# A change to a kernel

A Trainium2 kernel in Tile for eight cores. Each change is traced through the code before it is run; then its result is given, and at the end why.

## The inputs

From the reference program:

~~~python
D_MODEL = 1024
BATCH = 1
SEQ = 512
DEPTH = 2
GRID_W = 64
N_MEM = 256
HEAD_DIM = 64
NA_HEADS = 6
NA_KH = 8
NA_KW = 16
DIL_PAIRS = ((128, 1), (512, 4), (2048, 16))
DIL_HEADS_PER_GROUP = 2
DIL_HEADS = 6
MEM_HEADS = 4
D_A = 384
D_B = 384
D_B_OUT = 128
D_M = 256
N_BRANCH = 3
D_IN = 3 * D_A + 3 * D_B + D_M + N_BRANCH * D_MODEL
D_FF = 2816
CONV_W = 3
Q_BLOCK = 128
RMS_EPS = 1e-6
NEG_INF = -1e30
kernel_name = 'hybrid_na_dilated_mem_encoder'
_drawn_inputs = setup_float32
def setup_float32(seed: int = 0) -> dict:
    key = jax.random.key(0)
    ks = jax.random.split(key, 20)
    f32 = jnp.float32
    def nrm(k, shape, scale):
        return jax.random.normal(k, shape, f32) * scale
    def gain(k, shape):
        return 1.0 + 0.05 * jax.random.normal(k, shape, f32)
    return {
        'x': nrm(ks[0], (BATCH, SEQ, D_MODEL), 1.0),
        'mem': nrm(ks[1], (BATCH, N_MEM, D_MODEL), 1.0),
        'mem_norm_g': gain(ks[2], (D_MODEL,)),
        'g_pre_mix': gain(ks[3], (DEPTH, D_MODEL)),
        'w_in': nrm(ks[4], (DEPTH, D_MODEL, D_IN), D_MODEL ** -0.5),
        'rpb_na': nrm(ks[5], (DEPTH, NA_HEADS, 2 * NA_KH - 1, 2 * NA_KW - 1), 0.5),
        'w_mem_kv': nrm(ks[6], (DEPTH, D_MODEL, 2 * D_M), D_MODEL ** -0.5),
        'b_gate': nrm(ks[7], (DEPTH, N_BRANCH, D_MODEL), 0.1),
        'w_br_a': nrm(ks[8], (DEPTH, D_A, D_MODEL), D_A ** -0.5),
        'w_br_b': nrm(ks[9], (DEPTH, D_B_OUT, D_MODEL), D_B_OUT ** -0.5),
        'w_br_m': nrm(ks[10], (DEPTH, D_M, D_MODEL), D_M ** -0.5),
        'w_out': nrm(ks[11], (DEPTH, D_MODEL, D_MODEL), D_MODEL ** -0.5),
        'g_post_mix': gain(ks[12], (DEPTH, D_MODEL)),
        'g_pre_ffn': gain(ks[13], (DEPTH, D_MODEL)),
        'w_up': nrm(ks[14], (DEPTH, D_MODEL, 2 * D_FF), D_MODEL ** -0.5),
        'conv_w': nrm(ks[15], (DEPTH, CONV_W, 2 * D_FF), CONV_W ** -0.5),
        'conv_b': nrm(ks[16], (DEPTH, 2 * D_FF), 0.02),
        'w_down': nrm(ks[17], (DEPTH, D_FF, D_MODEL), D_FF ** -0.5),
        'g_post_ffn': gain(ks[18], (DEPTH, D_MODEL)),
    }
def setup_float32(seed=0):
    import zlib
    import numpy as np
    out = dict(_drawn_inputs(seed))
    spreads = {}
    factors = {}
    for name, (base, spread) in spreads.items():
        noise = np.random.default_rng([zlib.crc32(name.encode()), seed]).standard_normal(out[name].shape)
        drawn = base * np.exp(spread * noise) if base else spread * noise
        out[name] = __import__('jax').numpy.asarray(drawn.astype(out[name].dtype))
    for name, factor in factors.items():
        out[name] = (out[name] * factor).astype(out[name].dtype)
    return out
def setup_inputs():
    return {k: jnp.asarray(v).astype(jnp.bfloat16) for k, v in setup_float32(0).items()}
~~~

## The kernel

This version passes the check below. Parts that the changes do not touch are left out, as marked.

~~~python
import ml_dtypes
import numpy as np
import concourse.bass as bass
from concourse import mybir
BF = mybir.dt.bfloat16
F32 = mybir.dt.float32
ACTF = mybir.ActivationFunctionType
ALU = mybir.AluOpType
D = 1024
S = 512
EPS = 1e-6
NEG = -1e30
# ... lines 13 to 15 left out
LNEXP = "natural_log_exp_and_others"
EXPTANH = "exp_and_others"
GELU = "gelu_apprx_tanh_and_others"
def input_shard_spec():
    return {"x": (None, ("core_a", "core_b", "hbm"), None)}
def _tables():
    p = np.arange(128)
    a = (p // 64)[:, None, None]
    cq = (p % 64)[:, None, None]
    dr = np.arange(15)[None, :, None]
    ck = np.arange(64)[None, None, :]
    v = (64 * (dr - 7 - a) + ck - cq).astype(np.float32)
    dist = np.abs(v)
    mask = np.zeros((8, 128, 15, 64), np.float32)
    cs = np.clip(cq - 8, 0, 48)
    na = np.where((ck >= cs) & (ck < cs + 16), 0.0, NEG) + np.zeros_like(v)
    mask[0:3] = na
    for g, dil in enumerate((1, 4, 16)):
        ok = (dist <= 64 * dil) & (np.mod(dist, dil) == 0)
        mask[3 + g] = np.where(ok, 0.0, NEG)
    pc = np.zeros((8, 128, 8), np.float32)
    pc[0:6, :, 0] = 1.0
    pc[6:8, :, 1] = 1.0
    for g in range(3):
        for h in range(2):
            pc[3 + g, :, 2 + h] = -(2.0 ** (-8.0 * (2 * g + h + 1) / 6.0))
    pc[0:3, :, 4] = 1.0
    em = np.zeros((8, 2, 128), np.float32)
    for r in range(8):
        em[r, r // 4, (r % 2) * 64:(r % 2) * 64 + 64] = 1.0
    bf = ml_dtypes.bfloat16
    return mask.reshape(8 * 128, 960).astype(bf), pc.reshape(8 * 128, 8), em.reshape(8, 256).astype(bf)
def kernel(tc, ins, outs):
    nc = tc.nc
    mask_np, pc_np, em_np = _tables()
    mask_d = nc.inline_tensor(mask_np, name="masktab")
    pc_d = nc.inline_tensor(pc_np, name="pctab")
    em_d = nc.inline_tensor(em_np, name="emtab")
    id_d = nc.inline_tensor(np.eye(128).astype(ml_dtypes.bfloat16), name="idtab")
    from contextlib import ExitStack
    with ExitStack() as es:
        wp = es.enter_context(tc.sbuf_pool(name="wp", bufs=1))
# ... lines 58 to 70 stand in the diff
        def behind(ins, before, why):
            tc.add_manual_dep(ins.ins, before.ins.name, mybir.DependencyInfo(mybir.DependencyClass.NoSync, mybir.DependencyReason.DATA), reason=why)
        loads = []
        def ld(out, in_):
            d = nc.sync.dma_start(out=out, in_=in_)
            if loads:
                behind(d, loads[-1], "load order")
            loads.append(d)
            return d
        def act(*args, **kw):
            a = nc.scalar.activation(*args, **kw)
            if tables:
                behind(a, tables[-1], "table")
            acts.append(a)
        def table(name):
            t = nc.scalar.preload_act_table_set(name)
            for a in acts:
                behind(t, a, "table")
            if tables and not acts:
                behind(t, tables[-1], "table")
            acts.clear()
            tables.append(t)
        v3 = lambda t: t.rearrange("p (k t) -> p k t", t=64)
        table(LNEXP)
        x_sb = cp.tile([64, D], BF, name="x_sb")
        ld(x_sb[:], ins["x"][0, :, :])
        idb = cp.tile([128, 128], BF, name="idb")
        nc.scalar.dma_start(out=idb[:], in_=id_d[:, :])
        vec1 = cp.tile([128, 128], BF, name="vec1")
        nc.gpsimd.memset(vec1[:], 0.0)
        vrows = {"g_pre_mix": 0, "g_post_mix": 16, "g_pre_ffn": 32, "g_post_ffn": 48, "mem_norm_g": 64}
        nc.scalar.dma_start(out=vec1[0:16, :], in_=ins["g_pre_mix"][:, :].rearrange("l (k c) -> (l k) c", c=128))
        pid = nc.sync.partition_id()
# ... lines 104 to 109 stand in the diff
        def load_qkv(l, after=None):
            t = wp.tile([128, 3, 8, 128], BF, name="wqkv")
            if after is not None:
                after(t[0:1, 0, 0, 0:1])
            for i in range(3):
                ld(t[:, i, :, :], ins["w_in"][l, :, bass.ds(qcol + i * 384, 128)].rearrange("(k p) c -> p k c", p=128))
            wqkv[l] = t
        def load_gates(l):
            t = wp.tile([128, 8, 384], BF, name="wg")
            ld(t[:], ins["w_in"][l, :, bass.ds(pid * 384 + 2560, 384)].rearrange("(k p) c -> p k c", p=128))
            wg[l] = t
        def load_mid(l, after):
            t = wp.tile([128, 6, D], BF, name="wbr")
            after(t[0:1, 0, 0:1])
            ld(t[:, 0:3, :], ins["w_br_a"][l, :, :].rearrange("(k p) c -> p k c", p=128))
            ld(t[:, 3, :], ins["w_br_b"][l, :, :])
            ld(t[:, 4:6, :], ins["w_br_m"][l, :, :].rearrange("(k p) c -> p k c", p=128))
            wbr[l] = t
            t = wp.tile([128, 8, D], BF, name="wout")
            for j in range(4):
                ld(t[:, 2 * j:2 * j + 2, :], ins["w_out"][l, 256 * j:256 * j + 256, :].rearrange("(k p) c -> p k c", p=128))
            wout[l] = t
        def load_ffn(l, after):
            t = wp.tile([128, 2, 8, FC], BF, name="wup")
            after(t[0:1, 0, 0, 0:1])
            for half in range(2):
                ld(t[:, half, :, :], ins["w_up"][l, :, bass.ds(pid * FC + half * FF, FC)].rearrange("(k p) c -> p k c", p=128))
            wup[l] = t
            t = wp.tile([128, 3, D], BF, name="wdn")
            for j in range(3):
# ... lines 140 to 171 stand in the diff
        nc.vector.memset(ones[:], 1.0)
        vi = wp.tile([128, 960], mybir.dt.int32, name="wup")
        nc.gpsimd.iota(vi[:], [[1, 960]], base=-448, channel_multiplier=-1)
        def gexpand(ncols, rows, name, src):
            t = cp.tile([128, ncols, 64], BF, name=name)
            nc.vector.tensor_copy(t[:], src[:, rows:rows + ncols].unsqueeze(2).to_broadcast([128, ncols, 64]))
            return t
        gps = ttile()
        nc.tensor.transpose(gps[:, 0:16], vec1[0:16, :], idb[0:16, 0:16])
        gx = {}
# ... lines 182 to 187 stand in the diff
                h = a2.tile([128, KC * 64], BF, name="h")
                make_h(c, h)
                hs.append(h)
                ev.append(ap.tile([128, KC, 512], BF, name=f"ev{c}"))
            with tc.collective(replica_groups=GROUPS, shared_outs=[e[:] for e in ev], sems=2) as cc:
                incs = [cc.remote_dma_broadcast_einops(ev[c][:], v3(hs[c][:]), remote_sem=cc.sems[c], repeat="R p k t -> S p k (R t)") for c in range(2)]
# ... lines 194 to 200 stand in the diff
        act(junk[:], x_sb[:], ACTF.Square, accum_out=sx[:])
        act(sx[:], sx[:], ACTF.Ln, bias=eps[0:64, :], scale=1.0 / D)
        act(sx[:], sx[:], ACTF.Exp, scale=-0.5)
        xs = cp.tile([64, D], BF, name="xs")
        nc.vector.tensor_scalar(xs[:], x_sb[:], sx[:], None, op0=ALU.mult)
        xps = ttile()
        for k in range(8):
            nc.tensor.transpose(xps[:, k * 64:(k + 1) * 64], xs[:, k * 128:(k + 1) * 128], idb[0:64, 0:64])
# ... lines 209 to 217 stand in the diff
        cb = ins["conv_b"][:, :].rearrange("l (h c) -> (l h) c", h=2)
        for k in range(3):
# ... lines 220 to 239 stand in the diff
        for a in range(2):
            mj = cp.tile([128, D], BF, name="mj")
            act(mj[:], mem_sb[:, a, :], ACTF.Square, accum_out=ms[:, a:a + 1])
        act(ms[:], ms[:], ACTF.Ln, bias=eps[:], scale=1.0 / D)
        act(ms[:], ms[:], ACTF.Exp, scale=-0.5)
        mgp = ttile()
        nc.tensor.transpose(mgp[:, 0:128], vec1[:], idb[:])
        mgv = cp.tile([128, 8], F32, name="mgv")
        nc.vector.tensor_copy(mgv[:], mgp[:, 64:72])
        for a in range(2):
            nc.vector.tensor_scalar(mn[:, a, :], mem_sb[:, a, :], ms[:, a:a + 1], None, op0=ALU.mult)
            mp = ttile()
            for k in range(8):
                nc.tensor.transpose(mp[:, k * 128:(k + 1) * 128], mn[:, a, k * 128:(k + 1) * 128], idb[:])
            nc.vector.tensor_tensor(memT[:, :, a * 128:(a + 1) * 128], mp[:].rearrange("p (k t) -> p k t", t=128),
                                    mgv[:].unsqueeze(2).to_broadcast([128, 8, 128]), op=ALU.mult)
        kTm, vm = {}, {}
        def mem_kv(l):
            kTm[l] = cp.tile([128, 2, 256], BF, name="kTm")
            ps = ptile(pt)
            for k in range(8):
                nc.tensor.matmul(ps[:, 0:256], lhsT=wmkv[l][:, 0, k, :], rhs=memT[:, k, :], start=(k == 0), stop=(k == 7))
            nc.vector.tensor_scalar(kTm[l][:], ps[:, 0:256].unsqueeze(1).to_broadcast([128, 2, 256]), pc[:, 1:2], None, op0=ALU.mult)
            vm[l] = cp.tile([128, 2, 256], BF, name="vm")
            ps = ptile(pt)
            for a in range(2):
                for k in range(8):
                    nc.tensor.matmul(ps[:, a * 128:(a + 1) * 128], lhsT=memT[:, k, a * 128:(a + 1) * 128], rhs=wmkv[l][:, 1, k, :], start=(k == 0), stop=(k == 7))
            nc.vector.tensor_scalar(vm[l][:], ps[:, 0:256].unsqueeze(1).to_broadcast([128, 2, 256]), pc[:, 1:2], None, op0=ALU.mult)
        bias = cp.tile([128, 2, 960], F32, name="bias")
        alb = cp.tile([128, 2, 960], F32, name="alb")
        dist = wp.tile([128, 960], F32, name="wdn")
        nc.vector.scalar_tensor_tensor(dist[:], vi[:], -1.0, vi[:], op0=ALU.mult, op1=ALU.max)
        def make_bias(l):
            for h in range(2):
# ... lines 275 to 281 stand in the diff
        vec = cp.tile([128, 128], F32, name="vec")
        nc.vector.tensor_copy(vec[:], vps[:, 0:128])
        hb = cp.tile([128, 6], F32, name="hb")
        nc.vector.tensor_scalar(hb[:], vec[:, 72:78], 0.5, None, op0=ALU.mult)
        load_mid(0, lambda r: nc.gpsimd.tensor_copy(r, vec[0:1, 0:1]))
        for nm in ("g_post_mix", "g_pre_ffn", "g_post_ffn"):
# ... lines 288 to 336 stand in the diff
            for c in range(2):
# ... lines 338 to 356 stand in the diff
            def scores(t):
                out = []
                for h in range(2):
                    hp = slice(64 * h, 64 * h + 64)
                    ps = ptile(pm)
                    nc.tensor.matmul(ps[:], lhsT=qT[hp, t * 128:(t + 1) * 128], rhs=kT[hp, :], start=True, stop=True)
# ... lines 363 to 411 stand in the diff
            with tc.collective(replica_groups=GROUPS, shared_outs=[gr[:], mr[:], orv[:]], sems=3) as cc:
                i1 = cc.remote_dma_broadcast_einops(mr[:], mds[:].rearrange("p (s t) -> p s t", t=64), remote_sem=cc.sems[1], rearrange="R p S f -> S p R f")
                i2 = cc.remote_dma_broadcast_einops(orv[:], oT[:].rearrange("p (s t) -> p s t", t=64), remote_sem=cc.sems[2], rearrange="R p S f -> S p R f")
                i0 = cc.remote_dma_broadcast_einops(gr[:].rearrange("p r j t -> p r (j t)"), gs[:].rearrange("p r j t -> p r (j t)"), remote_sem=cc.sems[0], rearrange="R p S f -> S p R f")
                cc.wait_inc(cc.sems[1], i1, acquire=[mr[:]])
# ... lines 417 to 423 stand in the diff
                nc.tensor.matmul(mdp[:, i * 192:(i + 1) * 192], lhsT=emb[:, i * 128:(i + 1) * 128], rhs=mr[:, 3:6, :], start=True, stop=True)
            mdv = ap.tile([128, 384], F32, name="mdv")
            nc.vector.tensor_copy(mdv[:], mdp[:, 0:384])
            mm = lambda g: mdv[:, 64 * g:64 * g + 64]
            mx = ap.tile([128, 64], F32, name="mx")
            nc.vector.tensor_tensor(mx[:], mm(0), mm(1), op=ALU.max)
            nc.vector.tensor_tensor(mx[:], mx[:], mm(2), op=ALU.max)
            ew = ap.tile([128, 3, 64], F32, name="ew")
            nc.vector.tensor_tensor(ew[:], v3(mdv[:, 0:192]), bc(mx, 3), op=ALU.subtract)
            act(ew[:], ew[:], ACTF.Exp)
            table(LNEXP)
            nc.vector.tensor_tensor(ew[:], ew[:], v3(mdv[:, 192:384]), op=ALU.mult)
            sw = ap.tile([128, 64], F32, name="sw")
            nc.vector.tensor_tensor(sw[:], ew[:, 0, :], ew[:, 1, :], op=ALU.add)
            nc.vector.tensor_tensor(sw[:], sw[:], ew[:, 2, :], op=ALU.add)
            nc.vector.reciprocal(sw[:], sw[:])
            ob = ap.tile([128, 3, 64], F32, name="ob")
            nc.vector.tensor_tensor(ob[:], ew[:], orv[:, 3:6, :], op=ALU.mult)
            nc.vector.tensor_tensor(ob[:, 0, :], ob[:, 0, :], ob[:, 1, :], op=ALU.add)
            nc.vector.tensor_tensor(ob[:, 0, :], ob[:, 0, :], ob[:, 2, :], op=ALU.add)
            od = ap.tile([128, 64], BF, name="od")
            nc.vector.tensor_tensor(od[:], ob[:, 0, :], sw[:], op=ALU.mult)
            srcs = {0: [(k, orv[:, k, :]) for k in range(3)], 2: [(4, orv[:, 6, :]), (5, orv[:, 7, :])], 1: [(3, od[:])]}
            mg = ap.tile([128, 512], BF, name="mg")
            brp = {b: ptile(pm) for b in (0, 2, 1)}
            for c in range(2):
                cs = slice(c * 256, (c + 1) * 256)
                parts = []
                for b in (0, 2, 1):
                    ks = srcs[b]
                    ps = brp[b]
                    for i, (kt, r) in enumerate(ks):
                        for n in range(4 * c, 4 * c + 4):
                            nc.tensor.matmul(ps[:, n * 64:(n + 1) * 64], lhsT=wbr[l][:, kt, n * 128:(n + 1) * 128], rhs=r,
                                             start=(c == 0 and i == 0 and n == 0), stop=(i == len(ks) - 1), skip_group_check=True)
                    g = gr[:].rearrange("p r j t -> p (r j) t")[:, 8 * b + 4 * c:8 * b + 4 * c + 4, :]
                    m = ap.tile([128, 256], BF, name=f"m{b}{c}")
                    nc.vector.tensor_tensor(v3(m[:]), v3(ps[:, cs]), g, op=ALU.mult)
# ... lines 462 to 477 stand in the diff
            fs = []
            for j in range(3):
                n = 128 if j < 2 else 96
                us = []
                pss = [ptile(pm) for _ in range(2)]
                for c, half in ((0, 0), (0, 1), (1, 0), (1, 1)) if j == 0 else ((0, 0), (1, 0), (0, 1), (1, 1)):
                    if True:
                        for k in range(c * KC, (c + 1) * KC):
                            nc.tensor.matmul(pss[half][0:n, :], lhsT=wup[l][:, half, k, j * 128:j * 128 + n], rhs=hx(k), start=(k == 0), stop=(k == 7))
                for half in range(2):
                    ps = pss[half]
                    wc = [78 + 12 * j + (l * 3 + tap) * 2 + half for tap in range(3)]
                    bcol = 114 + 4 * j + l * 2 + half
                    u = a2.tile([128, 512], F32, name=f"u{half}")
                    act(u[0:n, :], ps[0:n, :], ACTF.Identity, bias=vec[0:n, bcol:bcol + 1], scale=vec[0:n, wc[1]:wc[1] + 1])
                    nc.vector.scalar_tensor_tensor(u[0:n, 1:512], ps[0:n, 0:511], vec[0:n, wc[0]:wc[0] + 1], u[0:n, 1:512], op0=ALU.mult, op1=ALU.add)
                    nc.vector.scalar_tensor_tensor(u[0:n, 0:511], ps[0:n, 1:512], vec[0:n, wc[2]:wc[2] + 1], u[0:n, 0:511], op0=ALU.mult, op1=ALU.add)
                    us.append(u)
                ga = a2.tile([128, 512], BF, name="ga")
                act(ga[0:n, :], us[0][0:n, :], ACTF.Gelu_apprx_tanh)
                f = ap.tile([128, 512], BF, name=f"f{j}")
                nc.vector.tensor_tensor(f[0:n, :], ga[0:n, :], us[1][0:n, :], op=ALU.mult)
                fs.append(f)
            table(LNEXP)
            if l == 0:
                mem_kv(1)
                make_bias(1)
            dps = [None] * 8
            def down(m, js):
# ... lines 507 to 513 stand in the diff
            pa = [ap.tile([128, 8, 2, 64], BF, name=f"pa{c}") for c in range(4)]
            with tc.collective(replica_groups=GROUPS, shared_outs=[r[:] for r in rv], sems=4) as cc:
                incs = []
                for m in range(8):
                    c, i = m // 2, m % 2
                    if m >= 6:
                        dps[m] = ptile(pm)
                        down(m, (0, 1))
                    down(m, (2,))
                    src = v3(dps[m][:])
                    if i == 0:
                        nc.vector.tensor_copy(pa[c][:, :, i, :], src)
                    else:
                        act(pa[c][:, :, i, :], src, ACTF.Copy)
# ... lines 528 to 542 stand in the diff
            ps = ttile()
            for k in range(2):
                nc.tensor.transpose(ps[0:64, k * 128:(k + 1) * 128], xo[:, (q * 2 + k) * 64:(q * 2 + k + 1) * 64], idb[:])
            o = ap.tile([64, 256], BF, name=f"ow{q}")
            if q % 2:
                act(o[:], ps[0:64, 0:256], ACTF.Copy)
            else:
                nc.vector.tensor_copy(o[:], ps[0:64, 0:256])
            ow.append(o)
        with tc.collective(replica_groups=GROUPS, shared_outs=[o[:] for o in oall], sems=4) as cc:
            incs = [cc.remote_dma_broadcast_einops(oall[q][:], ow[q][:], remote_sem=cc.sems[q], repeat="R p f -> S p R f") for q in range(4)]
            for q in range(4):
                cc.wait_inc(cc.sems[q], incs[q], acquire=[oall[q][:]])
        for q in range(4):
            ld(outs[0][0, :, q * 256:(q + 1) * 256].rearrange("(r t) d -> t r d", t=64), oall[q][:])
~~~

## The check

Each version is built for the chip and then run in the instruction-level simulator with its race detector on. The run must end, and the outputs must be finite and agree with the reference within bounds. A version can fail by a data race, a semaphore race, a deadlock, NaN or inf, wrong values, a read of memory that it has not written, or a refusal by the build. The simulator fills memory that was never written with NaN and refuses most reads of bytes that still belong to an earlier tile. Tile gives a tile its slot at its first write; tiles of one tag take their slots in the order in which the code first writes them, while other ready work may be reordered; a deadlock over slots is found when the kernel is built.

## Change 1, to the kernel above

~~~diff
--- before.py
+++ after.py
@@ -58,13 +58,15 @@
         cp = es.enter_context(tc.sbuf_pool(name="cp", bufs=1))
         ap = es.enter_context(tc.sbuf_pool(name="ap", bufs=1))
         a2 = es.enter_context(tc.sbuf_pool(name="a2", bufs=2))
+        a4 = es.enter_context(tc.sbuf_pool(name="a4", bufs=4))
         a3 = es.enter_context(tc.sbuf_pool(name="a3", bufs=3))
         dp = es.enter_context(tc.tile_pool(name="dp", bufs=1, space=bass.MemoryType.DRAM))
         pm = es.enter_context(tc.psum_pool(name="pm", bufs=4))
         pt = es.enter_context(tc.psum_pool(name="pt", bufs=2))
-        pv = es.enter_context(tc.psum_pool(name="pv", bufs=2))
+        pv = es.enter_context(tc.psum_pool(name="pv", bufs=1))
+        pg = es.enter_context(tc.psum_pool(name="pg", bufs=1))
         def ptile(pool):
-            return pool.tile([128, 512], F32, name={id(pm): "pmt", id(pt): "ptp", id(pv): "pvt"}[id(pool)])
+            return pool.tile([128, 512], F32, name={id(pm): "pmt", id(pt): "ptp", id(pv): "pvt", id(pg): "pgt"}[id(pool)])
         def ttile():
             return ptile(pt)[:].bitcast(BF)
         acts, tables = [], []
@@ -104,6 +106,20 @@
         third = (pid * 11) // 32
         qcol = pid * 128 + third * 768
         last = (pid + 1) // 8
+        L = 64 + 930 * 2 + 64
+        zb = cp.tile([64, 64], BF, name="zb")
+        nc.gpsimd.memset(zb[:], 0.0)
+        scr = dp.tile([64, L], BF, name="scr")
+        h0 = (pid % 3) * 2
+        ld(scr[:, 0:64], zb[:])
+        def load_rpb(l):
+            src = ins["rpb_na"][l, bass.ds(h0, 2), :, :].rearrange("h a b -> (h a b)").unsqueeze(0).to_broadcast([64, 930])
+            ld(scr[:, 64 + 930 * l:64 + 930 * (l + 1)], src)
+            if l == 1:
+                ld(scr[:, L - 64:L], zb[:])
+            else:
+                ld(scr[:, 994:1058], zb[:])
+        load_rpb(0)
         mem_sb = cp.tile([128, 2, D], BF, name="mem_sb")
         ld(mem_sb[:], ins["mem"][0, :, :].rearrange("(a p) d -> p a d", p=128))
         wqkv, wg, wup, wbr, wout, wmkv, wdn = {}, {}, {}, {}, {}, {}, {}
@@ -140,32 +156,23 @@
                 n = 128 if j < 2 else 96
                 ld(t[0:n, j, :], ins["w_down"][l, bass.ds(pid * FC + 128 * j, n), :])
             wdn[l] = t
-        def load_mkv(l, after):
+        def load_mkv(l, after=None):
             t = wp.tile([128, 2, 8, 128], BF, name="wmkv")
-            after(t[0:1, 0, 0, 0:1])
+            if after is not None:
+                after(t[0:1, 0, 0, 0:1])
             for i in range(2):
                 ld(t[:, i, :, :], ins["w_mem_kv"][l, :, bass.ds(last * 128 + i * 256, 128)].rearrange("(k p) c -> p k c", p=128))
             wmkv[l] = t
         load_qkv(0)
-        L = 64 + 930 * 2 + 64
-        zb = cp.tile([64, 64], BF, name="zb")
-        nc.gpsimd.memset(zb[:], 0.0)
-        scr = dp.tile([64, L], BF, name="scr")
-        h0 = (pid % 3) * 2
-        ld(scr[:, 0:64], zb[:])
-        ld(scr[:, L - 64:L], zb[:])
-        for l in range(2):
-            src = ins["rpb_na"][l, bass.ds(h0, 2), :, :].rearrange("h a b -> (h a b)").unsqueeze(0).to_broadcast([64, 930])
-            ld(scr[:, 64 + 930 * l:64 + 930 * (l + 1)], src)
         base = scr[:, :]
         rp = cp.tile([128, 2, 15, 64], BF, name="rp")
         nc.gpsimd.memset(rp[:], 0.0)
         def load_rp(l):
             for h in range(2):
                 off = 64 + 930 * l + 465 * h + 15
-                skew = bass.AP(tensor=base.tensor, offset=base.offset + off, ap=[[L - 1, 64], [31, 15], [1, 64]])
-                ld(rp[0:64, h, :, :], skew)
-            ld(rp[64:128, :, 1:15, :], rp[0:64, :, 0:14, :])
+                for a in range(2):
+                    skew = bass.AP(tensor=base.tensor, offset=base.offset + off, ap=[[L - 1, 64], [31, 15 - a], [1, 64]])
+                    ld(rp[64 * a:64 * a + 64, h, a:15, :], skew)
         eps = cp.tile([128, 1], F32, name="eps")
         nc.vector.memset(eps[:], EPS)
         ones = cp.tile([128, 128], BF, name="ones")
@@ -182,6 +189,10 @@
         for l in range(2):
             gx["g_pre_mix", l] = gexpand(8, 8 * l, f"gpm{l}", gps)
         KC = 4
+        def warm(n, rhs):
+            ps = ptile(pt)
+            for _ in range(n):
+                nc.tensor.matmul(ps[:, 0:rhs.shape[1]], lhsT=idb[:], rhs=rhs, start=True, stop=True, skip_group_check=True)
         def gather(make_h):
             ev, hs = [], []
             for c in range(2):
@@ -194,7 +205,8 @@
                 for c in range(2):
                     cc.wait_inc(cc.sems[c], incs[c], acquire=[ev[c][:]])
             def after(region):
-                nc.gpsimd.tensor_copy(region, ev[1][0:1, KC - 1, 0:1])
+                behind(nc.gpsimd.tensor_copy(region, hs[1][0:1, 0:1]), cc.triggers[-1], "load window")
+            warm(30, hs[0][:, 0:128])
             return (lambda k: ev[k // KC][:, k % KC, :]), after
         sx = cp.tile([64, 1], F32, name="sx")
         junk = cp.tile([64, D], BF, name="junk")
@@ -209,9 +221,13 @@
         def h_first(c, h):
             nc.vector.tensor_tensor(v3(h[:]), v3(xps[:, c * 256:(c + 1) * 256]), gx["g_pre_mix", 0][:, c * KC:(c + 1) * KC, :], op=ALU.mult)
         hx, after = gather(h_first)
+        pc = cp.tile([128, 8], F32, name="pc")
+        after(pc[0:1, 0:1])
+        ld(pc[:], pc_d[bass.ds(pid * 128, 128), :])
+        load_rp(0)
         for nm in ("g_post_mix", "g_pre_ffn", "g_post_ffn"):
             ld(vec1[vrows[nm]:vrows[nm] + 16, :], ins[nm][:, :].rearrange("l (k c) -> (l k) c", c=128))
-        nc.scalar.dma_start(out=vec1[64:72, :], in_=ins["mem_norm_g"][:].rearrange("(k c) -> k c", c=128))
+        ld(vec1[64:72, :], ins["mem_norm_g"][:].rearrange("(k c) -> k c", c=128))
         for l in range(2):
             ld(vec1[72 + 3 * l:75 + 3 * l, :], ins["b_gate"][l, :, :].rearrange("b d -> (b d)")[bass.ds(pid * 384, 384)].rearrange("(k c) -> k c", c=128))
         cw = ins["conv_w"][:, :, :].rearrange("l t (h c) -> (l t h) c", h=2)
@@ -220,20 +236,20 @@
             n = 128 if k < 2 else 96
             ld(vec1[78 + 12 * k:90 + 12 * k, 0:n], cw[:, bass.ds(pid * FC + 128 * k, n)])
             ld(vec1[114 + 4 * k:118 + 4 * k, 0:n], cb[:, bass.ds(pid * FC + 128 * k, n)])
+        mask = cp.tile([128, 960], BF, name="mask")
+        ld(mask[:], mask_d[bass.ds(pid * 128, 128), :])
+        load_mkv(0)
+        load_gates(0)
         emb = cp.tile([8, 256], BF, name="emb")
         ld(emb[:], em_d[:, :])
-        mask = cp.tile([128, 960], BF, name="mask")
-        ld(mask[:], mask_d[bass.ds(pid * 128, 128), :])
-        pc = cp.tile([128, 8], F32, name="pc")
-        ld(pc[:], pc_d[bass.ds(pid * 128, 128), :])
-        load_mkv(0, after)
-        load_rp(0)
-        load_gates(0)
         xT = cp.tile([128, 512], F32, name="xT")
         xps2 = ttile()
         for k in range(8):
             nc.tensor.transpose(xps2[:, k * 64:(k + 1) * 64], x_sb[:, k * 128:(k + 1) * 128], idb[0:64, 0:64])
         nc.vector.tensor_copy(xT[:], xps2[:, 0:512])
+        xg = ap.tile([128, 512], BF, name="xg")
+        twos = cp.tile([128, 128], BF, name="twos")
+        nc.vector.memset(twos[:], 2.0)
         memT = cp.tile([128, 8, 256], BF, name="memT")
         mn = cp.tile([128, 2, D], BF, name="mn")
         ms = cp.tile([128, 2], F32, name="ms")
@@ -275,7 +291,6 @@
                 if l == 0:
                     nc.vector.scalar_tensor_tensor(alb[:, h, :], dist[:], pc[:, 2 + h:3 + h], mask[:], op0=ALU.mult, op1=ALU.add)
                 nc.vector.scalar_tensor_tensor(bias[:, h, :], rp[:, h, :, :].rearrange("p a b -> p (a b)"), pc[:, 4:5], alb[:, h, :], op0=ALU.mult, op1=ALU.add)
-        mem_kv(0)
         make_bias(0)
         vps = ttile()
         nc.tensor.transpose(vps[:, 0:128], vec1[:], idb[:])
@@ -288,49 +303,91 @@
             for l in range(2):
                 gx[nm, l] = cp.tile([128, 8, 64], BF, name=f"{nm}{l}")
                 nc.gpsimd.tensor_copy(gx[nm, l][:], vec[:, vrows[nm] + 8 * l:vrows[nm] + 8 * l + 8].unsqueeze(2).to_broadcast([128, 8, 64]))
-        def rstd(sqs):
-            ss = ptile(pv)
-            blocks = [(q, i) for q in sqs for i in range(q.shape[1] // 64)]
-            for n, (q, i) in enumerate(blocks):
-                nc.tensor.matmul(ss[:, 0:64], lhsT=ones[:], rhs=q[:, i * 64:(i + 1) * 64], start=(n == 0), stop=(n == len(blocks) - 1))
+        def bc(t, n):
+            return t[:].unsqueeze(1).to_broadcast([128, n, 64])
+        def col_sum(pool, lhsT, blocks):
+            ss = ptile(pool)
+            parts = [(q, i) for q in blocks for i in range(q.shape[1] // 64)]
+            for n, (q, i) in enumerate(parts):
+                nc.tensor.matmul(ss[:, 0:64], lhsT=lhsT[:], rhs=q[:, i * 64:(i + 1) * 64], start=(n == 0), stop=(n == len(parts) - 1))
+            return ss[:, 0:64]
+        def rstd(ss):
             ln = a2.tile([128, 64], F32, name="ln")
-            act(ln[:], ss[:, 0:64], ACTF.Ln, bias=eps[:], scale=1.0 / D)
+            act(ln[:], ss, ACTF.Ln, bias=eps[:], scale=1.0 / D)
             rs = a2.tile([128, 64], F32, name="rs")
             act(rs[:], ln[:], ACTF.Exp, scale=-0.5)
             return rs
-        def bc(t, n):
-            return t[:].unsqueeze(1).to_broadcast([128, n, 64])
-        def postnorm(y, nm, l, nch, out=None):
-            w = 512 // nch
-            sqs = []
+        flat = lambda t: t[:].rearrange("p k t -> p (k t)")
+        def norms(ys, post, pre):
+            w = 512 // len(ys)
             yg = ap.tile([128, 512], BF, name="yg")
-            for c in range(nch):
+            u = ap.tile([128, 512], BF, name="u")
+            sq1, sq2, xy = [], [], []
+            for c, y in enumerate(ys):
                 s = slice(c * w, (c + 1) * w)
-                sq = ap.tile([128, w], BF, name=f"sq{nch}_{c}")
-                act(sq[:], y[:, s], ACTF.Square)
-                sqs.append(sq)
-                nc.vector.tensor_tensor(yg[:, s], y[:, s], gx[nm, l][:].rearrange("p k t -> p (k t)")[:, s], op=ALU.mult)
-            rs = rstd(sqs)
-            out = xT if out is None else out
-            t = ap.tile([128, 512], BF, name="t")
+                sq = ap.tile([128, w], BF, name=f"sq{w}_{c}")
+                act(sq[:], y, ACTF.Square)
+                sq1.append(sq)
+                nc.vector.tensor_tensor(yg[:, s], y, flat(gx[post])[:, s], op=ALU.mult)
+                sq = ap.tile([128, w], BF, name=f"sg{w}_{c}")
+                act(sq[:], yg[:, s], ACTF.Square)
+                sq2.append(sq)
+                q = ap.tile([128, w], BF, name=f"xy{w}_{c}")
+                nc.vector.tensor_tensor(q[:], xT[:, s], yg[:, s], op=ALU.mult)
+                xy.append(q)
+            rs = rstd(col_sum(pv, ones, sq1))
+            sc, sb = col_sum(pm, ones, sq2), col_sum(pg, twos, xy)
+            warm(24, yg[:, 384:512])
             for c in range(2):
                 s = slice(c * 256, (c + 1) * 256)
-                nc.vector.tensor_tensor(v3(t[:, s]), v3(yg[:, s]), bc(rs, 4), op=ALU.mult)
-                nc.vector.tensor_tensor(out[:, s], xT[:, s], t[:, s], op=ALU.add)
-        def prenorm(nm, l):
-            sqs = []
-            xg = ap.tile([128, 512], BF, name="xg")
+                nc.vector.tensor_tensor(u[:, s], yg[:, s], flat(gx[pre])[:, s], op=ALU.mult)
+            ss = a2.tile([128, 64], F32, name="sxx")
+            p1 = a2.tile([128, 64], F32, name="p1")
+            nc.vector.tensor_tensor(p1[:], sc, rs[:], op=ALU.mult)
+            nc.vector.tensor_tensor(p1[:], p1[:], sb, op=ALU.add)
+            nc.vector.tensor_tensor(p1[:], p1[:], rs[:], op=ALU.mult)
+            nc.vector.tensor_tensor(ss[:], p1[:], sxx[0][:], op=ALU.add)
+            nc.vector.tensor_scalar(ss[:], ss[:], 0.0, None, op0=ALU.max)
+            sxx[0] = ss
+            rs2 = rstd(ss[:])
             for c in range(2):
                 s = slice(c * 256, (c + 1) * 256)
-                sq = a2.tile([128, 256], BF, name="sqx")
-                act(sq[:], xT[:, s], ACTF.Square)
+                nc.vector.tensor_tensor(v3(u[:, s]), v3(u[:, s]), bc(rs, 4), op=ALU.mult)
+                nc.vector.tensor_tensor(u[:, s], u[:, s], xg[:, s], op=ALU.add)
+            make_h = lambda c, h: nc.vector.tensor_tensor(v3(h[:]), v3(u[:, c * 256:(c + 1) * 256]), bc(rs2, 4), op=ALU.mult)
+            def update(nxt):
+                t = ap.tile([128, 512], BF, name="t")
+                nc.gpsimd.tensor_tensor(v3(t[:]), v3(yg[:]), bc(rs, 8), op=ALU.mult)
+                nc.gpsimd.tensor_tensor(xT[:], xT[:], t[:], op=ALU.add)
+                if nxt is not None:
+                    nc.gpsimd.tensor_tensor(xg[:], xT[:], flat(gx[nxt]), op=ALU.mult)
+            return make_h, update
+        def last_norm(ys, post, out):
+            w = 512 // len(ys)
+            yg = ap.tile([128, 512], BF, name="yg")
+            sqs = []
+            for c, y in enumerate(ys):
+                s = slice(c * w, (c + 1) * w)
+                sq = ap.tile([128, w], BF, name=f"sq{w}_{c}")
+                act(sq[:], y, ACTF.Square)
                 sqs.append(sq)
-                nc.gpsimd.tensor_tensor(xg[:, s], xT[:, s], gx[nm, l][:].rearrange("p k t -> p (k t)")[:, s], op=ALU.mult)
-            rs = rstd(sqs)
-            return lambda c, h: nc.vector.tensor_tensor(v3(h[:]), v3(xg[:, c * 256:(c + 1) * 256]), bc(rs, 4), op=ALU.mult)
+                nc.vector.tensor_tensor(yg[:, s], y, flat(gx[post])[:, s], op=ALU.mult)
+            rs = rstd(col_sum(pv, ones, sqs))
+            t = ap.tile([128, 512], BF, name="t")
+            for c in range(4):
+                s = slice(c * 128, (c + 1) * 128)
+                nc.vector.tensor_tensor(v3(t[:, s]), v3(yg[:, s]), bc(rs, 2), op=ALU.mult)
+                nc.vector.tensor_tensor(out[:, s], xT[:, s], t[:, s], op=ALU.add)
+        nc.gpsimd.tensor_tensor(xg[:], xT[:], flat(gx["g_pre_ffn", 0]), op=ALU.mult)
+        sqx = ap.tile([128, 512], BF, name="yg")
+        act(sqx[:], xT[:], ACTF.Square)
+        sx0 = a2.tile([128, 64], F32, name="sxx")
+        nc.vector.tensor_copy(sx0[:], col_sum(pv, ones, [sqx]))
+        sxx = [sx0]
         for l in range(2):
             if l == 1:
-                hx, after = gather(prenorm("g_pre_mix", 1))
+                hx, after = gather(make_h)
+                update(("g_pre_ffn", 1))
                 load_mid(1, after)
             table(EXPTANH)
             ps_q, ps_k, ps_v = ptile(pm), ptile(pm), ptile(pm)
@@ -338,19 +395,21 @@
                 for i, ps in ((0, ps_q), (1, ps_k)):
                     for k in range(c * KC, (c + 1) * KC):
                         nc.tensor.matmul(ps[:], lhsT=wqkv[l][:, i, k, :], rhs=hx(k), start=(k == 0), stop=(k == 7))
+            if l == 0:
+                mem_kv(0)
             qT = ap.tile([128, 512], BF, name="qT")
             act(qT[:], ps_q[:], ACTF.Copy, scale=0.125)
             kT = ap.tile([128, 512], BF, name="kT")
             nc.vector.scalar_tensor_tensor(kT[:], ps_k[:], pc[:, 0:1], kTm[l][:].rearrange("p a b -> p (a b)"), op0=ALU.mult, op1=ALU.add)
-            for j in range(4):
-                for k in range(8):
-                    nc.tensor.matmul(ps_v[:, j * 128:(j + 1) * 128], lhsT=hx(k)[:, 128 * j:128 * j + 128], rhs=wqkv[l][:, 2, k, :], start=(k == 0), stop=(k == 7))
-            vS = ap.tile([128, 4, 128], BF, name="vS")
-            nc.vector.scalar_tensor_tensor(vS[:].rearrange("p a b -> p (a b)"), ps_v[:], pc[:, 0:1], vm[l][:].rearrange("p a b -> p (a b)"), op0=ALU.mult, op1=ALU.add)
+            def values(js):
+                for j in js:
+                    for k in range(8):
+                        nc.tensor.matmul(ps_v[:, j * 128:(j + 1) * 128], lhsT=hx(k)[:, 128 * j:128 * j + 128], rhs=wqkv[l][:, 2, k, :], start=(k == 0), stop=(k == 7))
             negm = ap.tile([128, 4, 2], F32, name="negm")
             den = ap.tile([128, 4, 2], F32, name="den")
             rden = ap.tile([128, 4, 2], F32, name="rden")
             o_ps = ptile(pv)
+            mds = ap.tile([8, 512], BF, name="mds")
             oT = ap.tile([128, 512], BF, name="oT")
             gs = ap.tile([128, 8, 3, 64], BF, name="gs")
             md = ap.tile([128, 4, 8], BF, name="md")
@@ -363,49 +422,74 @@
                     out.append(ps)
                 return out
             def gate_cols(j):
-                ps = ptile(pm)
+                ps = ptile(pg)
                 for k in range(8):
                     nc.tensor.matmul(ps[:], lhsT=wg[l][:, k, j * 128:(j + 1) * 128], rhs=hx(k), start=(k == 0), stop=(k == 7))
                 ge = a2.tile([128, 512], F32, name="ge")
                 act(ge[:], ps[:], ACTF.Tanh, bias=hb[:, 3 * l + j:3 * l + j + 1], scale=0.5)
                 nc.gpsimd.tensor_scalar(gs[:, :, j, :], v3(ge[:]), 0.5, 0.5, op0=ALU.mult, op1=ALU.add)
-            sc_ps = scores(0)
-            for t in range(4):
-                cur = sc_ps
+            def softmax(t, sps):
                 prs = []
                 for h in range(2):
                     sc = a3.tile([128, 512], F32, name="sc")
                     b0 = (7 - 2 * t) * 64
-                    nc.vector.tensor_tensor_reduce(sc[:], cur[h][:], bias[:, h, b0:b0 + 512], scale=-1.0, scalar=3.0e38, op0=ALU.add, op1=ALU.min, accum_out=negm[:, t, h:h + 1])
-                    pr = a3.tile([128, 512], BF, name="pr")
+                    nc.vector.tensor_tensor_reduce(sc[:], sps[h][:], bias[:, h, b0:b0 + 512], scale=-1.0, scalar=3.0e38, op0=ALU.add, op1=ALU.min, accum_out=negm[:, t, h:h + 1])
+                    pr = a4.tile([128, 512], BF, name="pr")
                     act(pr[:], sc[:], ACTF.Exp, bias=negm[:, t, h:h + 1], scale=-1.0, accum_out=den[:, t, h:h + 1])
                     nc.vector.reciprocal(rden[:, t, h:h + 1], den[:, t, h:h + 1])
-                    nc.vector.tensor_scalar(pr[:], pr[:], rden[:, t, h:h + 1], None, op0=ALU.mult)
+                    (nc.gpsimd if t < 3 else nc.vector).tensor_scalar(pr[:], pr[:], rden[:, t, h:h + 1], None, op0=ALU.mult)
                     prs.append(pr)
-                if t < 3:
-                    sc_ps = scores(t + 1)
+                return prs
+            def turn(prs):
+                out = []
                 for h in range(2):
-                    hp = slice(64 * h, 64 * h + 64)
                     pp = ttile()
                     for k in range(4):
                         nc.tensor.transpose(pp[:, k * 128:(k + 1) * 128], prs[h][:, k * 128:(k + 1) * 128], idb[:])
-                    pT = a3.tile([128, 512], BF, name="pT")
+                    pT = a4.tile([128, 512], BF, name="pT")
                     nc.vector.tensor_copy(pT[:], pp[:, 0:512])
+                    out.append(pT)
+                return out
+            def apply(t, pTs):
+                for h in range(2):
+                    hp = slice(64 * h, 64 * h + 64)
                     for k in range(4):
-                        nc.tensor.matmul(o_ps[hp, t * 128:(t + 1) * 128], lhsT=vS[:, k, hp], rhs=pT[:, k * 128:(k + 1) * 128], start=(k == 0), stop=(k == 3), skip_group_check=True)
-            for i, (src, sgn) in enumerate(((negm, -1.0), (den, 1.0))):
-                hi = md[:, :, 4 * i:4 * i + 2]
-                nc.vector.tensor_scalar(hi, src[:], sgn, None, op0=ALU.mult)
-                nc.vector.scalar_tensor_tensor(md[:, :, 4 * i + 2:4 * i + 4], src[:], sgn, hi, op0=ALU.mult, op1=ALU.subtract)
-            mp = ttile()
-            for t in range(4):
-                nc.tensor.transpose(mp[0:8, t * 128:(t + 1) * 128], md[:, t, :], idb[:])
-            mds = ap.tile([8, 512], BF, name="mds")
-            act(mds[:], mp[0:8, 0:512], ACTF.Copy)
-            for c in range(2):
-                nc.vector.tensor_copy(oT[:, c * 256:(c + 1) * 256], o_ps[:, c * 256:(c + 1) * 256])
-            for j in range(3):
-                gate_cols(j)
+                        nc.tensor.matmul(o_ps[hp, t * 128:(t + 1) * 128], lhsT=vS[:, k, hp], rhs=pTs[h][:, k * 128:(k + 1) * 128], start=(k == 0), stop=(k == 3), skip_group_check=True)
+            def stats():
+                for i, (src, sgn) in enumerate(((negm, -1.0), (den, 1.0))):
+                    hi = md[:, :, 4 * i:4 * i + 2]
+                    nc.gpsimd.tensor_scalar(hi, src[:], sgn, None, op0=ALU.mult)
+                    nc.vector.scalar_tensor_tensor(md[:, :, 4 * i + 2:4 * i + 4], src[:], sgn, hi, op0=ALU.mult, op1=ALU.subtract)
+                mp = ttile()
+                for t in range(4):
+                    nc.tensor.transpose(mp[0:8, t * 128:(t + 1) * 128], md[:, t, :], idb[:])
+                act(mds[:], mp[0:8, 0:512], ACTF.Copy)
+            values((0, 1))
+            s0 = scores(0)
+            p0 = softmax(0, s0)
+            values((2, 3))
+            vS = ap.tile([128, 4, 128], BF, name="vS")
+            nc.vector.scalar_tensor_tensor(vS[:].rearrange("p a b -> p (a b)"), ps_v[:], pc[:, 0:1], vm[l][:].rearrange("p a b -> p (a b)"), op0=ALU.mult, op1=ALU.add)
+            s1 = scores(1)
+            p1_ = softmax(1, s1)
+            gate_cols(0)
+            t0 = turn(p0)
+            s2 = scores(2)
+            p2 = softmax(2, s2)
+            apply(0, t0)
+            t1 = turn(p1_)
+            s3 = scores(3)
+            p3 = softmax(3, s3)
+            apply(1, t1)
+            gate_cols(1)
+            t2 = turn(p2)
+            apply(2, t2)
+            nc.vector.tensor_copy(oT[:, 0:256], o_ps[:, 0:256])
+            t3 = turn(p3)
+            stats()
+            apply(3, t3)
+            nc.vector.tensor_copy(oT[:, 256:512], o_ps[:, 256:512])
+            gate_cols(2)
             gr = ap.tile([128, 8, 3, 64], BF, name="gr")
             mr = ap.tile([8, 8, 64], BF, name="mr")
             orv = ap.tile([128, 8, 64], BF, name="orv")
@@ -417,7 +501,7 @@
                 cc.wait_inc(cc.sems[2], i2, acquire=[orv[:]])
                 cc.wait_inc(cc.sems[0], i0, acquire=[gr[:]])
             def after_o(region):
-                nc.gpsimd.tensor_copy(region, gr[0:1, 7, 2, 0:1])
+                behind(nc.gpsimd.tensor_copy(region, gs[0:1, 7, 2, 0:1]), cc.triggers[-1], "load window")
             load_ffn(l, after_o)
             mdp = ptile(pv)
             for i in range(2):
@@ -462,16 +546,19 @@
                     parts.append(m)
                 nc.vector.tensor_tensor(mg[:, cs], parts[0][:], parts[1][:], op=ALU.add)
                 nc.vector.tensor_tensor(mg[:, cs], mg[:, cs], parts[2][:], op=ALU.add)
-            y = ptile(pm)
-            for k in range(8):
-                for n in range(8):
-                    nc.tensor.matmul(y[:, n * 64:(n + 1) * 64], lhsT=wout[l][:, k, n * 128:(n + 1) * 128], rhs=mg[:, k * 64:(k + 1) * 64],
-                                     start=(k == 0 and n == 0), stop=(k == 7), skip_group_check=True)
-            postnorm(y[:], "g_post_mix", l, 2)
-            hx, after = gather(prenorm("g_pre_ffn", l))
+            ys = [ptile(pm), ptile(pt)]
+            for ks, ns in ((range(4), range(8)), (range(4, 8), range(4)), (range(4, 8), range(4, 8))):
+                for k in ks:
+                    for n in ns:
+                        nc.tensor.matmul(ys[n // 4][:, n % 4 * 64:(n % 4 + 1) * 64], lhsT=wout[l][:, k, n * 128:(n + 1) * 128], rhs=mg[:, k * 64:(k + 1) * 64],
+                                         start=(k == 0 and n % 4 == 0), stop=(k == 7), skip_group_check=True)
+            make_h, update = norms([y[:, 0:256] for y in ys], ("g_post_mix", l), ("g_pre_ffn", l))
+            hx, after = gather(make_h)
+            update(("g_pre_mix", 1) if l == 0 else None)
             table(GELU)
             if l == 0:
                 load_mkv(1, after)
+                load_rpb(1)
                 load_rp(1)
                 load_qkv(1)
                 load_gates(1)
@@ -507,7 +594,7 @@
                 for j in js:
                     n = 128 if j < 2 else 96
                     nc.tensor.matmul(dps[m][:], lhsT=wdn[l][0:n, j, m * 128:(m + 1) * 128], rhs=fs[j][0:n, :], start=(j == 0), stop=(j == 2))
-            for m, pool in enumerate((pt, pt, pv, pv, pm, pm)):
+            for m, pool in enumerate((pt, pt, pv, pg, pm, pm)):
                 dps[m] = ptile(pool)
                 down(m, (0, 1))
             rv = [ap.tile([128, 8, 128], BF, name=f"rv{c}") for c in range(4)]
@@ -528,15 +615,16 @@
                         incs.append(cc.remote_dma_broadcast_einops(rv[c][:], pa[c][:].rearrange("p s n t -> p s (n t)"), remote_sem=cc.sems[c], rearrange="R p S f -> S p R f"))
                 for c in range(4):
                     cc.wait_inc(cc.sems[c], incs[c], acquire=[rv[c][:]])
-            y = ptile(pv)
+            ys = [ptile(pt), ptile(pt)]
             for c in range(4):
                 for r in range(8):
-                    nc.tensor.matmul(y[:, c * 128:(c + 1) * 128], lhsT=idb[:], rhs=rv[c][:, r, :], start=(r == 0), stop=(r == 7), skip_group_check=True)
+                    nc.tensor.matmul(ys[c // 2][:, c % 2 * 128:(c % 2 + 1) * 128], lhsT=idb[:], rhs=rv[c][:, r, :], start=(r == 0), stop=(r == 7), skip_group_check=True)
+            yb = [ys[c // 2][:, c % 2 * 128:(c % 2 + 1) * 128] for c in range(4)]
             if l == 0:
-                postnorm(y[:], "g_post_ffn", l, 4)
+                make_h, update = norms(yb, ("g_post_ffn", 0), ("g_pre_mix", 1))
             else:
                 xo = ap.tile([128, 512], BF, name="xo")
-                postnorm(y[:], "g_post_ffn", l, 4, out=xo)
+                last_norm(yb, ("g_post_ffn", 1), xo)
         oall = [wp.tile([64, 8, 256], BF, name=nm) for nm in ("wout", "wbr", "wup", "wg")]
         ow = []
         for q in range(4):
~~~

### Trace

1. Hunks in order.
   - Pools: `a4` (4 bufs) is new; PSUM becomes `pm` 4, `pt` 2, `pv` 1, `pg` 1.
   - `scr`, `zb`, `h0` move up; `load_rpb(l)` is new and is called for layer 0.
   - `load_mkv` gets an optional `after`; `load_rp` reads the skew twice, for a=0 and a=1.
   - `warm` is new; the load-window copy now reads `hs[1]` and is ordered behind `cc.triggers[-1]`.
   - After the first gather: `pc`, then `load_rpb(0)`; `mem_norm_g` moves to the sync queue.
   - `load_rp(0)` is removed from the later load group; `mask`, `load_mkv(0)`, `load_gates(0)` are reordered; `xg` is now made here and `twos` is new.
   - `mem_kv(0)` moves into the layer loop.
   - `postnorm`/`prenorm` become `norms`, `update`, `last_norm`.
   - Attention becomes a pipeline over `pg`, `a4`.
   - The mixer output and FFN output each use two PSUM tiles; layer 1 gains `load_rpb(1)` before `load_rp(1)`.

2. PSUM space. Each pool tile is `[128, 512]` F32, 2 KiB, one bank: 4 + 2 + 1 + 1 = 8 banks, exactly the eight of a partition. `ptile` has a name for `pg`. It fits.

3. The scratch row. L = 64 + 1860 + 64 = 1988. Layer 0 data occupies 64:994 and zeros go to 0:64 and 994:1058. A layer-0 skew with h=1 has off = 64 + 465 + 15 = 544; its last column at partition 0 is 544 + 31·14 + 63 = 1041, below 1058. At partition 63 with h=0 the first column is 79 − 63 = 16. For layer 1, h=1 the last is 1474 + 497 = 1971, below 1988, and 1924:1988 is zeroed by the `l == 1` branch. `load_rpb(1)` overwrites 994:1058 with real data in 994:1924. All columns any skew could name are written.

4. The two-pass skew. For a=1 the pattern has 14 rows and lands in `rp[64:128, h, 1:15, :]`, holding rows 0 to 13, the same as the removed `ld(rp[64:128, :, 1:15, :], rp[0:64, :, 0:14, :])`. Shapes agree: 64 × 14 × 64 on both sides.

5. Who calls `load_rp`? In the old text `load_rp(0)` stood between `load_mkv(0, after)` and `load_gates(0)`; the diff removes it. The new lines after the first gather are `after(pc[0:1, 0:1])`, `ld(pc[:], ...)`, `load_rpb(0)`. That last call has the name with a b, and fills `scr` a second time with identical bytes. The only remaining call of the skew loader is `load_rp(1)` in the `l == 0` branch after the FFN gather. No line loads `rp` for layer 0.

6. What does `make_bias(0)` then read? `nc.gpsimd.memset(rp[:], 0.0)` has written all of `rp`, so the read is neither NaN nor unwritten. The bias is `rp * pc[:, 4:5] + alb`; with rp = 0 it is only the mask and distance term. Could `load_rp(1)` reach it? It is emitted after `make_bias(0)`, so tile tracking makes it wait for that read; layer 1 gets its own correct table.

7. Size of the error. `pc[0:3, :, 4] = 1.0`: cores 0 to 2 hold the six neighbourhood heads, whose layer-0 scores lack `rpb_na[0]`, drawn at 0.5 standard deviation. Each probability is off by a factor of about exp(0.5·n), over at most 128 keys, so these averages move by some tens of percent. They enter `orv[:, 0:3, :]`, one of three branches, and `g_post_mix` normalisation rescales the sum to unit size before the residual. The output should move by around ten percent, far beyond bf16 rounding. The bound itself is not printed.

8. The duplicate write of `scr`: could it race? Both sets of loads write the same DRAM tile through `ld`, and Tile tracks WAW on it. Nothing reads between them. Harmless.

9. The norm algebra. `sc` sums yg², `sb` sums 2·xT·yg through `twos`; `p1 = (sc*rs + sb)*rs`, plus `sxx[0]`, equals the sum of (xT + rs·yg)². Each VectorE add or multiply has at most one PSUM input. `u` becomes yg·g·rs + xg, with `xg` made from g_pre_ffn 0, then g_pre_mix 1, then g_pre_ffn 1, each before its use. The GpSimd operations in `update` touch SBUF only.

10. Slots in attention. `pr` in `a4`: p0 and p1_ take four, and the first `pr` of softmax 2 waits for `turn(p0)`, written earlier. `pT`: t2 needs `apply(0, t0)`, also earlier. `ps_v` is read into `vS` before `scores(1)`; `s0` takes the fourth `pm` slot and one freed by qT or kT. `kT` needs `kTm`, made by `mem_kv(0)` just before in `pt`. `o_ps` holds `pv` until `oT` is copied, and then `mdp` takes it. No cycle appears.

11. Slots elsewhere. The down projections take pt, pt, pv, pg, pm, pm, then two more pm: eight banks. FFN `ys` takes both `pt` slots after the m=0 and m=1 evacuations. In `norms`, `warm` needs a `pt` slot, released once Square and the `yg` multiply have read `ys`; none of these needs `warm`.

12. Accumulation flags. The mixer `ys` start at k=0, n=0 and n=4, once per bank; other columns find clear bits and overwrite, as the Trainium skill's PSUM page says for a group whose start is issued first there. The FFN `ys` open a second start at c odd, after the even group has finished in TensorE order, so only bits are cleared, not data.

13. `after` regions: a one-element copy from `hs[1]` (BF) into `pc` (F32) on GpSimd, then the DMA overwrites all of `pc`. The manual edge names `cc.triggers[-1]`, whose construction is not printed; no fault is shown there.

14. Weighing: the sure finding is the missing `load_rp(0)`, replaced by a second `load_rpb(0)`. It holds on every schedule, produces finite numbers because of the memset, and nothing in the pools, banks or ordering fails ahead of it. The forecast is finite but wrong output, from layer-0 neighbourhood attention without its relative position bias.

Verdict before the run: it gives wrong values (chance of passing: 4 in 100).

### Result

The version passed the check.

## Why change 1 passed

A near version deadlocked:

~~~text
concourse.bass_interp.DeadlockException: Deadlock detected!
Tile sxx_895 (needed by I-900, InstTensorTensor from kernel.py::349) is waiting for a slot of tag 'sxx' (without tag= or offset=, a tile's tag is its name) of pool 'cp' (bufs=1); all of that tag's slots are held by sxx_338.
If the tiles on a line above must be live at the same time, raise bufs= for their tag or give some of them another tag.
Core 0, ins I-901, InstTensorScalarPtr from kernel.py::350 deadlocked waiting for instruction I-900, InstTensorTensor from kernel.py::349 to complete in instruction I-901
[cut]
~~~

From that version to this one:

~~~diff
--- before.py
+++ after.py
@@ -342,5 +342,5 @@
                 s = slice(c * 256, (c + 1) * 256)
                 nc.vector.tensor_tensor(u[:, s], yg[:, s], flat(gx[pre])[:, s], op=ALU.mult)
-            ss = cp.tile([128, 64], F32, name="sxx")
+            ss = a2.tile([128, 64], F32, name="sxx")
             p1 = a2.tile([128, 64], F32, name="p1")
             nc.vector.tensor_tensor(p1[:], sc, rs[:], op=ALU.mult)
@@ -382,5 +382,5 @@
         sqx = ap.tile([128, 512], BF, name="yg")
         act(sqx[:], xT[:], ACTF.Square)
-        sx0 = cp.tile([128, 64], F32, name="sxx")
+        sx0 = a2.tile([128, 64], F32, name="sxx")
         nc.vector.tensor_copy(sx0[:], col_sum(pv, ones, [sqx]))
         sxx = [sx0]
~~~

The place where the near version broke is the carried sum of squares. In `norms`, `nc.vector.tensor_tensor(ss[:], p1[:], sxx[0][:], op=ALU.add)` makes the first write of the new `sxx` tile while reading the old one, so two tiles of that tag must be live together.

The rule, from the stated slot behaviour and the message: a first write needs a slot, and a slot is freed only after its old tile's last reader, which here is that same instruction. With `cp` (`bufs=1`) it waits for itself. The message fits: `sxx_895`, needed by I-900, waits while `sxx_338` holds the only slot. Counted from the hunk header, where the `ss` tile is line 344, line 349 is this add (I-900) and line 350 the following `tensor_scalar` with max (I-901); `sxx_338` is `sx0`, the only tile of that tag written before the first `norms`.

`ss = a2.tile([128, 64], F32, name="sxx")` and the same pool for `sx0` give two slots. Four tiles are made: `sx0`, then layer 0 mixer, layer 0 FFN, layer 1 mixer. The third takes `sx0`'s slot, last read in the first `norms`; the fourth takes the second's. No third live tile is ever needed.

The layer 0 bias is present too: `load_rp(0)` follows `ld(pc[:], ...)`.

On a chip. No chip run of this version is shown, and a pass in the simulator leaves that open.

The trace in hindsight. Step 5 is false. It says the added call "has the name with a b, and fills `scr` a second time"; the diff's line after `ld(pc[:], pc_d[bass.ds(pid * 128, 128), :])` is `load_rp(0)`. `load_rpb(0)` is called once, right after its definition. The trace misread the name of the moved call. Step 1 misreads the same line, and steps 6, 7, 8 and 14 build on it: no missing skew load, no unbiased layer 0, no duplicate write. The move only places the skew reads earlier, still after the scratch fill and before `make_bias(0)`. The passing version does not have the named fault.

Step 9 checked the algebra around `sxx[0]`, but no step counted that tag's slots, the place where the near version shown failed. The two `a2.tile(..., name="sxx")` lines and `bufs=2` settle it by reading alone.

To carry over. When a change carries a value from one tile to the next of the same tag, give that tag two slots if the new tile's first write reads the old one. When a call moves, compare its exact name at the old and new place before calling it lost.
